# A change to a kernel

A Trainium2 kernel in Tile for eight cores. Each change is traced through the code before it is run; then its result is given, and at the end why.

## The inputs

From the reference program:

~~~python
D_MODEL = 1024
BATCH = 1
SEQ = 128
DEPTH = 2
DEC_BATCH = 1
DEC_SEQ = 1024
PAST_LEN = 128
GRID_W = 64
HEAD_DIM = 64
N_ATT_HEADS = 4
ATT_WIDTH = N_ATT_HEADS * 2 * HEAD_DIM
N_FOURIER_GROUPS = 4
FOURIER_GROUP_DIM = 64
FOURIER_WIDTH = N_FOURIER_GROUPS * FOURIER_GROUP_DIM
N_GMLP_HEADS = 4
GMLP_HEAD_DIM = 64
GMLP_WIDTH = N_GMLP_HEADS * GMLP_HEAD_DIM
CHUNK = 128
MIX_WIDTH = ATT_WIDTH + FOURIER_WIDTH + GMLP_WIDTH
IN_WIDTH = 4 * ATT_WIDTH + 2 * FOURIER_WIDTH + 3 * GMLP_WIDTH
ROPE_THETA = 10000.0
DEEPNORM_ALPHA = (2.0 * DEPTH) ** 0.25
DEEPNORM_BETA = (8.0 * DEPTH) ** -0.25
LN_EPS = 1e-5
RMS_EPS = 1e-5
BLOCK_Q = 128
kernel_name = 'hybrid_diffattn_fnet_gmlp_flow_step'
_drawn_inputs = setup_float32
def setup_float32(seed: int = 0) -> dict:
    key = jax.random.key(0)
    ks = jax.random.split(key, 20)
    f32 = jnp.float32
    def nrm(k, shape, s):
        return jax.random.normal(k, shape, f32) * s
    return {
        'x_prompt': nrm(ks[0], (BATCH, SEQ, D_MODEL), 1.0),
        'x_sample': nrm(ks[1], (DEC_BATCH, DEC_SEQ, D_MODEL), 1.0),
        'c': nrm(ks[2], (DEC_BATCH, D_MODEL), 1.0),
        'cache_k': nrm(ks[3], (DEC_BATCH, DEPTH, N_ATT_HEADS, PAST_LEN, 2 * HEAD_DIM), 1.0),
        'cache_v': nrm(ks[4], (DEC_BATCH, DEPTH, N_ATT_HEADS, PAST_LEN, 2 * HEAD_DIM), 1.0),
        'c_ctx': nrm(ks[5], (D_MODEL,), 1.0),
        'w_ada': nrm(ks[6], (DEPTH, D_MODEL, 3 * D_MODEL), D_MODEL ** -0.5),
        'b_ada': nrm(ks[7], (DEPTH, 3 * D_MODEL), 0.02),
        'w_in': nrm(ks[8], (DEPTH, D_MODEL, IN_WIDTH), D_MODEL ** -0.5),
        'w_out': nrm(ks[9], (DEPTH, MIX_WIDTH, D_MODEL), DEEPNORM_BETA * MIX_WIDTH ** -0.5),
        'lam_q1': nrm(ks[10], (DEPTH, HEAD_DIM), 0.1),
        'lam_k1': nrm(ks[11], (DEPTH, HEAD_DIM), 0.1),
        'lam_q2': nrm(ks[12], (DEPTH, HEAD_DIM), 0.1),
        'lam_k2': nrm(ks[13], (DEPTH, HEAD_DIM), 0.1),
        'subln_w': 1.0 + nrm(ks[14], (DEPTH, 2 * HEAD_DIM), 0.02),
        'fourier_w': nrm(ks[15], (DEPTH, N_FOURIER_GROUPS, FOURIER_GROUP_DIM, FOURIER_GROUP_DIM), FOURIER_GROUP_DIM ** -0.5),
        'gmlp_ws': nrm(ks[16], (DEPTH, N_GMLP_HEADS, CHUNK, CHUNK), CHUNK ** -0.5),
        'gmlp_bs': nrm(ks[17], (DEPTH, N_GMLP_HEADS, CHUNK), 0.02),
        'ln_g': 1.0 + nrm(ks[18], (DEPTH, D_MODEL), 0.02),
        'ln_b': nrm(ks[19], (DEPTH, D_MODEL), 0.02),
    }
def setup_float32(seed=0):
    import zlib
    import numpy as np
    out = dict(_drawn_inputs(seed))
    spreads = {}
    factors = {'cache_k': 6.319,
     'cache_v': 5.984,
     'lam_q1': 8.0,
     'lam_k1': 8.0,
     'lam_q2': 5.034,
     'lam_k2': 4.164,
     'subln_w': 8.0,
     'gmlp_bs': 8.0}
    for name, (base, spread) in spreads.items():
        noise = np.random.default_rng([zlib.crc32(name.encode()), seed]).standard_normal(out[name].shape)
        drawn = base * np.exp(spread * noise) if base else spread * noise
        out[name] = __import__('jax').numpy.asarray(drawn.astype(out[name].dtype))
    for name, factor in factors.items():
        out[name] = (out[name] * factor).astype(out[name].dtype)
    return out
def setup_inputs():
    return {k: jnp.asarray(v).astype(jnp.bfloat16) for k, v in setup_float32(0).items()}
~~~

## The kernel

This version passes the check below. Parts that the changes do not touch are left out, as marked.

~~~python
import math
import numpy as np
import ml_dtypes
import concourse.bass as bass
from concourse import mybir
from concourse.replica_groups import get_cc_xor_peer_info
BF = mybir.dt.bfloat16
F32 = mybir.dt.float32
I32 = mybir.dt.int32
ALU = mybir.AluOpType
ACTF = mybir.ActivationFunctionType
AX = mybir.AxisListType
G8 = [list(range(8))]
SH = ("core_a", "core_b", "hbm")
R = 144
ALPHA = 4.0 ** 0.25
EPS = 1e-5
def input_shard_spec():
    return {
        "x_prompt": (None, SH, None),
        "x_sample": (None, SH, None),
        "w_ada": (None, None, SH),
        "b_ada": (None, SH),
    }
# ... lines 25 to 35 left out
    per = np.zeros((8, 128, 288 + 2048), np.float64)
# ... lines 37 to 56 left out
def op(bank=None, after=(), since=None, cols=None, **alts):
    if "P" in alts and cols is None:
        cols = alts["P"] * 2400.0
    return bank, after, since, alts, cols
class Streams:
    LAT = 0.17
    TICK = 3.4133
    GROUPS = {"S0": ("S00", "S01", "S02"), "S1": ("S10", "S11", "S12")}
    def __init__(self, make):
        self.make = make
        self.reset()
    def reset(self, phase=0.0, prio={}):
        self.t = dict.fromkeys("PAVG", 0.0)
        self.ev = {}
        self.streams = []
        self.cur = 0.0
        self.owner = {}
        self.prio = prio
        self.phase = phase
        self.cols = {-1: 3100.0, -2: 3100.0}
        self.bank = dict.fromkeys(("z0", "z1") + self.GROUPS["S0"] + self.GROUPS["S1"], 0.0)
    def speed(self, t):
        k = int((t + self.phase) // self.TICK)
        if self.cols.get(k - 1, 0.0) < 3100.0:
            return 0.5
        return 0.8125 if self.cols.get(k - 2, 0.0) >= 3100.0 else 1.0
    def count(self, b, d, n):
        k = int((b + self.phase) // self.TICK)
        while n > 0:
            f = min(1.0, ((k + 1) * self.TICK - self.phase - b) / d) if d > 0 else 1.0
            self.cols[k] = self.cols.get(k, 0.0) + n * f
            n -= n * f
            d -= (k + 1) * self.TICK - self.phase - b
            b = (k + 1) * self.TICK - self.phase
            k += 1
            if d <= 1e-9:
                break
    def spawn(self, gen, name):
        r = next(gen, None)
        if r is not None:
            self.streams.append([gen, self.prio.get(name, 0.0), self.cur, r, name])
    def done(self, name):
        self.ev[name] = self.cur
    def free(self, tile):
        for k in self.owner.pop(id(tile))[0]:
            self.bank[k] = self.cur
    def start(self, ready, after, since):
        ts = [self.ev.get(a) if not isinstance(a, float) else a for a in after]
        return None if None in ts else max([ready if since is None else since] + ts)
    def find(self, kind, t0):
        if kind == "S":
            c = [(max(self.bank[k] for k in ks), ks) for ks in self.GROUPS.values() if all(self.bank[k] is not None for k in ks)]
            return min(c, default=None)
        c = [(max(self.bank[k], t0), (k,)) for k in ("z0", "z1") if self.bank[k] is not None]
        want = [self.start(r[2], r[3][1], r[3][2]) for r in self.streams if r[3][0] == "S"]
        if all(w is None or w > t0 + 2.5 for w in want):
            c += [(max(t, t0), (k,)) for k, t in self.bank.items() if k[0] == "S" and t is not None]
        return min(c, default=None)
# ... lines 115 to 153 left out
def kernel(tc, ins, outs):
    nc = tc.nc
    V, S, T, P, Y = nc.vector, nc.scalar, nc.tensor, nc.gpsimd, nc.sync
# ... lines 157 to 159 left out
    with tc.sbuf_pool(name="w", bufs=1) as W, tc.sbuf_pool(name="a", bufs=1) as A, \
            tc.sbuf_pool(name="t", bufs=1) as B, tc.psum_pool(name="ps", bufs=2) as PS:
        turn = [0, 0]
        OFF = {"S0": 0, "S1": 3, "z0": 6, "z1": 7}
        def bank(tag):
            n = OFF[tag[:2]] + (int(tag[2]) if len(tag) == 3 else 0)
            return PS.tile([128, 1536 if tag in ("S0", "S1") else 512], F32, tag=tag, name=tag, bufs=1, offset=2048 * n)[:]
        def shaped(a, shape, dt=F32):
            n = math.prod(shape[1:])
            a = (a if dt == F32 else a.bitcast(dt))[0:shape[0], 0:n]
            if len(shape) == 3:
                return a.rearrange("p (a b) -> p a b", a=shape[1])
            if len(shape) == 4:
                return a.rearrange("p (a b c) -> p a b c", a=shape[1], b=shape[2])
            return a
        def zt(shape=None, dt=F32):
            turn[0] ^= 1
            return shaped(bank("z%d" % turn[0]), shape or [128, 512], dt)
        def st():
            turn[1] ^= 1
            return bank("S%d" % turn[1])
        Q = Streams(bank)
        ET = mybir.EngineType
        with tc.manual_schedule(engines={ET.PE, ET.Activation, ET.DVE, ET.SP}):
            DEPTH = 3
            chain = []
            def dep(a, b, why):
                tc.add_manual_dep(a.ins, b.ins.name, mybir.DependencyInfo(mybir.DependencyClass.Sync, mybir.DependencyReason.DATA), reason=why)
            def ld(out, in_, after=None):
                i = Y.dma_start(out=out, in_=in_)
                if len(chain) >= DEPTH:
                    dep(i, chain[-DEPTH], "bounded load queue")
                if after is not None:
                    dep(i, after, "load order")
                chain.append(i)
            vr = A.tile([22, 128], BF, name="vr")
# ... lines 196 to 199 left out
            com = W.tile([128, 512], BF, name="com")
            Y.dma_start(out=com[:], in_=d_common[:, :])
            wada = [W.tile([128, 8, 384], BF, name=f"wada{l}", tag="wada") for l in range(2)]
            def load_wada(l, raw=False):
                (Y.dma_start if raw else ld)(out=wada[l][:], in_=ins["w_ada"][l].rearrange("(k p) c -> p k c", p=128))
            xr = B.tile([128, 1024], BF, name="xr", tag="xr", bufs=2)
            xc0 = A.tile([16, 1024], BF, name="xc0")
            Y.dma_start(out=xc0[:], in_=ins["x_prompt"][0])
            Y.dma_start(out=xr[:], in_=ins["x_sample"][0])
            load_wada(0, True)
            win = [{}, {}]
            def load_win(l, name, c0, n, after=None):
                if name in "kvqg" and len(name) == 1:
                    pair = "kv" if name in "kv" else "qg"
                    if pair not in win[l]:
                        win[l][pair] = W.tile([128, 8, 1024], BF, name=f"w{pair}{l}", tag=f"w{pair}")
                    o = 512 * pair.index(name)
                    t = win[l][pair][:, :, o:o + 512]
                else:
                    t = W.tile([128, 8, n], BF, name=f"w{name}{l}", tag=f"w{name}")[:]
                src = ins["w_in"][l, :, c0:c0 + n].rearrange("(k p) c -> p k c", p=128)
                for k in range(0, 8, 8 * 256 // n):
                    ld(t[:, k:k + 2048 // n, :], src[:, k:k + 2048 // n, :], after)
                win[l][name] = t
            def load_wout(l):
                t = W.tile([128, 8, 1024], BF, name=f"wout{l}", tag="wout")
                src = ins["w_out"][l].rearrange("(k p) c -> p k c", p=128)
                for k in (4, 6, 0, 2):
                    ld(t[:, k:k + 2, :], src[:, k:k + 2, :])
                win[l]["out"] = t
            load_win(0, "k", 512, 512)
            pid = Y.partition_id()
            per = W.tile([128, 288 + 2048], BF, name="per")
# ... lines 233 to 237 left out
            onesk = W.tile([128, 128], BF, name="onesk")
            V.memset(onesk[:], 1.0 / 1024)
            ones1 = W.tile([128, 128], BF, name="ones1")
            V.memset(ones1[:], 1.0)
            epsT = W.tile([128, 1], F32, name="epsT")
            V.memset(epsT[:], EPS)
            def warm(n):
                z = zt()
                for _ in range(n):
                    T.matmul(z[:], onesk[:], wz[:], start=True, stop=True)
            wz = W.tile([128, 512], BF, name="wz")
            V.memset(wz[:], 0.0)
            warm(8)
            def rsqrt(out, v, eps):
                S.activation(out, v, ACTF.Ln, bias=eps)
                S.activation(out, out, ACTF.Exp, scale=-0.5)
            def rstd_rows(src, name):
                p = src.shape[0]
                bs = B.tile([p, 2, 6], F32, tag=name + "_b", name=name + "b")
                for i in range(2):
                    V.bn_stats(bs[:, i, :], src[:, 512 * i:512 * i + 512])
                mv = B.tile([p, 2], F32, tag=name + "_m", name=name + "m")
                V.bn_aggr(mv[:], bs[:].rearrange("p a b -> p (a b)"))
                rs = B.tile([p, 1], F32, tag=name + "_r", name=name + "_r")
                rsqrt(rs[:], mv[:, 1:2], epsT[0:p, 0:1])
                return mv[:, 0:1], rs[:, 0:1]
            def norm_rows(src, st=None):
                m, rs = st or rstd_rows(src, "ln" + str(src.shape[0]))
                n = B.tile([src.shape[0], 1024], BF, tag="nrm" + str(src.shape[0]), name="nrm")
                V.tensor_scalar(n[:], src, m, rs, ALU.subtract, ALU.mult)
                return n
            def bl(t, n):
                return t.unsqueeze(2).to_broadcast([t.shape[0], t.shape[1], n])
            def bm(t, n):
                return t.unsqueeze(1).to_broadcast([t.shape[0], n, t.shape[1]])
            def norm_cols(src, out):
                sq = B.tile([128, 8, 16], BF, tag="csq", name="csq")
                hi = B.tile([128, 8, 16], BF, tag="chi", name="chi")
# ... lines 276 to 283 left out
                m = B.tile([128, 2, 16], F32, tag="cm", name="cm")
                S.copy(m[:], ps[:])
                yield
                v_ = B.tile([128, 16], F32, tag="cv_", name="cv_")
                P.tensor_tensor(v_[:], m[:, 0, :], m[:, 0, :], ALU.mult)
                P.tensor_tensor(v_[:], m[:, 1, :], v_[:], ALU.subtract)
                rs = B.tile([128, 16], F32, tag="crs", name="crs")
                rsqrt(rs[:], v_[:], epsT[:, 0:1])
                yield
                t = B.tile([128, 8, 16], F32, tag="ct", name="ct")
# ... lines 294 to 299 left out
            cT = A.tile([128, 22], F32, name="cT")
            V.tensor_copy(cT[:], cT_ps[:])
            ce = A.tile([128, 16], F32, name="ce")
# ... lines 303 to 306 left out
            sc = A.tile([128, 2, 8], BF, name="sc")
            V.tensor_mul(sc[:].rearrange("p a b -> p (a b)"), cT[:, 0:16], ce[:])
            def mod_mine(l):
                mp = zt([128, 3, 2])
                for t in range(3):
                    for k in range(8):
                        T.matmul(mp[:, t, :], wada[l][:, k, t * 128:(t + 1) * 128], sc[:, :, k], start=(k == 0), stop=(k == 7))
                mm = A.tile([128, 3, 2], F32, name=f"mm{l}")
                return mm, V.tensor_add(mm[:], mp[:], cT[:, 16 + 3 * l:19 + 3 * l].unsqueeze(2).to_broadcast([128, 3, 2]))
            def gather(dst, src, stream, pattern="R p f -> S p R f"):
                with tc.collective(replica_groups=G8, shared_outs=[dst], sems=1, stream=stream) as cc:
                    (recv,) = cc.sems
                    cc.remote_dma_broadcast_einops(dst, src, remote_sem=recv, repeat=pattern)
                    cc.wait_inc(recv, 16, acquire=[dst])
            modg = [A.tile([128, 8, 6], F32, name=f"modg{l}") for l in range(2)]
# ... lines 322 to 328 left out
            xc = B.tile([128, 8, 16], F32, tag="xc", name="xc", bufs=2)
# ... lines 330 to 333 left out
            nc0 = B.tile([128, 8, 16], F32, tag="ct", name="ct")
            V.tensor_copy(nc0[:], xcn_[:])
            def turned(n):
                zz = [shaped(bank("S0%d" % i), [128, 8, 128], BF) for i in range(2)]
                for k in range(8):
                    T.transpose(zz[k % 2][:, k // 2, :], n[:, k * 128:(k + 1) * 128], ident)
                return zz
# ... lines 341 to 347 left out
            v2 = A.tile([34, 128], BF, name="v2")
# ... lines 349 to 351 left out
            lamt = A.tile([2, 4, 64], BF, name="lamt")
            for i, n in enumerate(["lam_q1", "lam_k1", "lam_q2", "lam_k2"]):
                P.dma_start(out=lamt[:, i, :], in_=ins[n][:, :])
            ck = A.tile([128, 2, 4, 128], BF, name="ck")
            cv = W.tile([128, 2, 4, 128], BF, name="cv")
            gw = A.tile([128, 2, 4, 128], BF, name="gw")
            wf = A.tile([128, 2, 2, 128], BF, name="wf")
            V.memset(wf[:], 0.0)
            bsT = W.tile([128, 2, 2, R], BF, name="bsT")
            bsf = A.tile([128, 2, 2, 128], BF, name="bsf")
            def load_cache(l):
                ld(out=ck[:, l], in_=ins["cache_k"][0, l].rearrange("h k d -> k h d"))
                ld(out=cv[:, l], in_=ins["cache_v"][0, l].rearrange("h k d -> k h d"))
            load_cache(0)
            def load_small(l):
                ld(out=gw[:, l], in_=ins["gmlp_ws"][l].rearrange("h p q -> p h q"))
                for half in range(2):
                    ld(
                        out=wf[half * 64:half * 64 + 64, l, :, half * 64:half * 64 + 64],
                        in_=ins["fourier_w"][l].rearrange("(p h) m e -> h m p e", h=2)[half])
                    ld(
                        out=bsf[half * 64:half * 64 + 64, l, :, :],
                        in_=ins["gmlp_bs"][l].rearrange("(p h) q -> h p q", h=2)[half].unsqueeze(0).to_broadcast([64, 2, 128]))
            def load_lnp(l):
                g_ = W.tile([128, 1024], BF, name=f"gR{l}", tag="gR")
                b_ = W.tile([128, 1024], BF, name=f"bR{l}", tag="bR")
                ld(out=g_[:], in_=ins["ln_g"][l:l + 1, :].to_broadcast([128, 1024]))
                ld(out=b_[:], in_=ins["ln_b"][l:l + 1, :].to_broadcast([128, 1024]))
                return g_, b_
            RL = (("f", 2048), ("m", 2816), ("gf", 2304), ("u", 2560), ("gm", 3072))
            v2T = A.tile([128, 34], F32, name="v2T")
            nlam = W.tile([128, 2], F32, name="nlam")
            subs = W.tile([128, 2], F32, name="subs")
            lam_init = [0.8 - 0.6 * math.exp(-0.3 * l) for l in range(2)]
            ckT = W.tile([128, 2, 4, 128], BF, name="ckT")
            wsT = W.tile([128, 2, 4, 128], BF, name="wsT")
            wsTo = W.tile([128, 2, 4, 16], BF, name="wsTo")
            cw = W.tile([128, 2, 2, 2, 128], BF, name="cw")
            pidp = S.partition_id()
            TIMES = [dict(wk=0., wv=2., wq=5.3, ckl=6.7, v2=3., wf=8.7, wm=10.3, wgf=15.2, wu=16.8, wgm=21.6, wg=24.8, per=28.1, small=32.4,
                          wout=38.6, wada1=43., ck1=49.),
                     dict(wk=0., wv=0., wq=0., wf=0., wm=0., ck0=0., par=0., per=0., small=0., wout=0., wgf=0., wu=0., wgm=0., wg=0.)]
            PRIO = [dict(context=-2.41, context_kv=-2.33, f_proj=-3.0, flip0=-2.57, flip1=-2.36, flip2=-2.39, flip3=-3.0, fourier=-2.39, gate0=-2.39, gate2=-1.75, gate4=-2.36, gate6=-2.0, gateNone=-2.58, gate_row=-2.39, gmlp=-2.38, k_proj=-4.0, k_send=-4.0, keep_warm=0.05, keys0=-3.0, params0=-2.71, params_b=-2.39, prep_keys=-1.56, prep_next=0.0, q_proj=-3.61, scores0=-2.75, scores1=-2.39, scores2=-2.39, scores3=-2.1, split_rows=-2.39, tail=-2.38, v_proj=-1.8, values0=-2.34, values1=-2.39, values2=-2.38, values3=-2.39),
                    dict(context=-0.48, context_kv=-0.41, f_proj=-3.19, flip0=-1.15, flip1=-0.48, flip2=-1.18, flip3=-0.9, fourier=-0.48, gate0=-0.23, gate2=-0.48, gate4=-0.45, gate6=-0.48, gateNone=0.0, gate_row=-0.34, gmlp=-0.48, k_proj=-4.0, k_send=-4.0, keep_warm=0.6, params_b=-0.73, q_proj=-3.5, scores0=-0.48, scores1=-0.48, scores2=-0.48, scores3=-0.48, split_rows=-0.49, tail=-0.34, v_proj=-1.86, values0=-0.48, values1=-0.6, values2=-0.48, values3=-0.63)]
            def trans4(src, dst, copy=None):
                pp = zt([128, 4, 128], BF)
                for h in range(4):
                    T.transpose(pp[:, h, :], src[:, h, :], ident)
                (copy or V.tensor_copy)(dst, pp[:])
            qcp = W.tile([128, 4, 32], BF, name="qcp")
            V.memset(qcp[:], 0.0)
            idL = W.tile([128, 2, 128], BF, name="idL")
            qp = W.tile([128, 2, 4, 128], BF, name="qp")
            V.memset(qp[:], 0.0)
            for l in range(2):
# ... lines 407 to 409 left out
                s1 = B.tile([128, 8, 2], F32, tag="s1", name="s1")
                V.tensor_scalar_add(s1[:], mg[:, 8:16, :], 1.0)
                hT = B.tile([128, 8, R], BF, tag="hT", name="hT")
# ... lines 413 to 422 left out
                def proj(ps_ap, wt, col):
                    for k in range(8):
                        T.matmul(ps_ap, wt[:, k, col:col + 128], hT[:, k, :], start=(k == 0), stop=(k == 7))
                def rowproj(ps_ap, wt, c0, n):
                    for k in range(8):
                        T.matmul(ps_ap, hT[:, k, 0:128], wt[:, k, c0:c0 + n], start=(k == 0), stop=(k == 7))
                def ctxproj(ps_ap, wt, col):
                    for k in range(8):
                        T.matmul(ps_ap, wt[:, k, col:col + 128], hT[:, k, 128:R], start=(k == 0), stop=(k == 7))
                def two(s, i):
                    return s[:, 512 * i:512 * i + 288].rearrange("p (a b) -> p a b", a=2)
                Q.reset((.5, 0.)[l], PRIO[l])
                pk = B.tile([128, 576], BF, tag="pk", name="pk")
                pv = B.tile([128, 576], BF, tag="pv", name="pv")
                pf = B.tile([128, 320], BF, tag="pf", name="pf")
                vm = B.tile([128, 8, 64], BF, tag="vm", name="vm")
                ksb = B.tile([128, 4, R], BF, tag="ksb", name="ksb")
                t1 = B.tile([128, 4, 128], BF, tag="rk1", name="rk1")
                t2 = B.tile([128, 4, 128], BF, tag="rk2", name="rk2")
                qsb = B.tile([128, 4, R], BF, tag="qsb", name="qsb")
                q1 = B.tile([128, 4, 128], F32, tag="rq1", name="rq1")
                q2 = B.tile([128, 4, 128], F32, tag="rq2", name="rq2")
                kall = W.tile([128, 8, 576], BF, name="kall", tag="kall")
                vall = W.tile([128, 8, 576], BF, name="vall", tag="vall")
                fall = W.tile([128, 8, 320], BF, name="fall", tag="fall")
                def k_proj(i):
# ... lines 449 to 467 left out
                    V.tensor_add(pk[:, 256 * i:256 * i + 256].rearrange("p (a b) -> p a b", a=2), t1[:, sl], t2[:, sl])
                    Q.done(("k", i))
                def k_send():
                    yield op(A=.15, after=[("k", 0), ("k", 1)])
                    S.copy(pk[:, 512:576].rearrange("p (a b) -> p a b", a=4), ksb[:, :, 128:R])
                    gather(kall[:], pk[:], "k")
                    Q.ev["kall"] = Q.cur + (8., 6.)[l]
                def q_proj(i):
                    z_ = yield op("z", P=1.0, after=["wq"])
                    z = shaped(z_, [128, 2, R])
                    sl = slice(2 * i, 2 * i + 2)
                    for j in range(2):
                        proj(z[:, j, :], w["q"], (2 * i + j) * 128)
                    t0 = Q.cur
                    yield op(A=.3)
                    S.activation(qsb[:, sl, :], z, ACTF.Copy, scale=0.125)
                    sw_ = yield op("z", P=.12)
                    sw = shaped(sw_, [128, 2, 128])
                    T.matmul(sw, perm, qsb[:, sl, 0:128], start=True, stop=True)
                    ts = Q.cur
                    yield op(since=t0, V=.34)
                    V.scalar_tensor_tensor(q1[:, sl, :], z[:, :, 0:128], 0.125, bm(cosT, 2), ALU.mult, ALU.mult)
                    Q.free(z_)
                    yield op(since=ts, V=.34)
                    V.tensor_mul(q2[:, sl], sw, bm(sinT, 2))
                    Q.free(sw_)
                    t0 = Q.cur
                    for m in range(2):
                        ms = slice(64 * m, 64 * m + 64)
                        e = yield op(since=t0, V=.34)
                        EG[e].tensor_tensor(qp[ms, m, sl], q1[ms, sl], q2[ms, sl], ALU.add)
                    Q.done(("q", i))
                def v_proj():
# ... lines 501 to 509 left out
                    yield op(V=.13)
                    V.tensor_copy(pv[:, 512:576], z2[:, 0:64])
                    Q.free(z2)
                    gather(vall[:], pv[:], "v")
                    Q.ev["vall"] = Q.cur + (10., 6.)[l]
                def f_proj():
                    z = yield op("z", P=1.8, after=["wf", "wm"])
                    rowproj(z[:, 0:256], w["f"], 0, 256)
                    rowproj(z[:, 256:512], w["m"], 0, 256)
                    t0 = Q.cur
                    z2 = yield op("z", P=.45, cols=512.)
                    for t in range(4):
                        wt = w["f"] if t < 2 else w["m"]
                        ctxproj(z2[:, 16 * t:16 * t + 16], wt, (t % 2) * 128)
                    yield op(since=t0, A=.27)
                    S.copy(pf[:, 0:256], z[:, 0:256])
                    yield op(V=.13)
                    V.tensor_copy(pf[:, 256:320], z2[:, 0:64])
                    Q.free(z2)
                    gather(fall[:], pf[:], "f")
                    Q.ev["fall"] = Q.cur + (10., 7.)[l]
                    yield op(A=.27)
                    S.copy(vm[:, 0:4, :].rearrange("p a b -> p (a b)"), z[:, 256:512])
                    Q.free(z)
                    Q.done("fvm")
                def params0():
                    z_ = yield op("z", P=.06, cols=34., after=["v2"])
                    v2p = shaped(z_, [128, 34], BF)
                    T.transpose(v2p, v2[:], ident[0:34, 0:34])
# ... lines 539 to 542 left out
                    ones2 = A.tile([2, 128], F32, name="ones2")
                    V.memset(ones2[:], 1.0)
                    yield op(V=.15)
                    lp = A.tile([2, 2, 64], F32, name="lp")
                    V.tensor_mul(lp[:], lamt[:, 0::2, :], lamt[:, 1::2, :])
                    yield op(V=.15)
                    ls = A.tile([2, 2], F32, name="ls")
# ... lines 550 to 553 left out
                    nl = A.tile([2, 1], F32, name="nl")
                    V.tensor_sub(nl[:], ls[:, 1:2], ls[:, 0:1])
                    yield op(V=.07)
                    i2 = A.tile([2, 2], F32, name="i2")
# ... lines 558 to 567 left out
                    Q.free(z_)
                    Q.done("par")
                def keys0():
                    yield op(V=.0, after=["ckl"])
                    yield from tr4(ck[:, 0], ckT[:, 0])
                    Q.done("ck0")
                if l == 0:
                    for nme, c0 in RL:
                        load_win(0, nme, c0, 256)
                    load_win(0, "g", 1536, 512)
                    ld(per[:, 288:], per_src[:, 288:])
                    load_small(0)
                    load_wout(0)
                    gR, bR = load_lnp(0)
                    load_wada(1)
                    for nme, c0, n in (("k", 512, 512), ("v", 1024, 512)):
                        load_win(1, nme, c0, n)
                    load_cache(1)
                    load_small(1)
                    load_win(1, "q", 0, 512)
                    for nme, c0 in RL:
                        load_win(1, nme, c0, 256)
                    load_win(1, "g", 1536, 512)
                sg = B.tile([128, 8, R], BF, tag="sg", name="sg")
                uT = B.tile([128, 2, R], BF, tag="uT", name="uT")
                mT = B.tile([128, 8, R], BF, tag="mT", name="mT")
                gB = B.tile([128, 1024], BF, tag="gB", name="gB")
                CP = {"A": S.copy, "V": V.tensor_copy, "G": P.tensor_copy}
                EG = {"V": V, "G": P}
                def gates(*jobs):
                    for name, wt, c0, a, tag in jobs:
# ... lines 599 to 609 left out
                        zs = B.tile([128, 2, R], F32, tag={"a": "zsa", "b": "zsb", "c": "ksb", "d": "pk"}[tag], name="zs")
# ... lines 611 to 613 left out
                        e = B.tile([128, 2, R], F32, tag={"a": "tha", "b": "thb", "c": "qsb", "d": "pv"}[tag], name="th")
# ... lines 615 to 623 left out
                def scores(h, m):
# ... lines 625 to 629 left out
                    ng = B.tile([128, 1], F32, tag="ls_g", name="ng", bufs=8)
                    V.tensor_reduce(ng[:], s[:, 0:1152], axis=AX.X, op=ALU.max, negate=True)
                    yield op(A=1.2, after=[("aT", 0, j0) for j0 in (0, 5) if h == 3])
                    pe = B.tile([128, 1152], BF, tag="ls_p%d%d" % (h % 3, m), name="pe")
                    sm = B.tile([128, 1], F32, tag="ls_m", name="sm", bufs=8)
# ... lines 635 to 638 left out
                def flip(h, aT, j0, n):
                    tp = yield op("z", P=.055 * n)
                    tb = tp.bitcast(BF)
                    for j in range(n):
                        T.transpose(tb[:, 128 * j:128 * j + 128], probs[h, 1][0][:, (j0 + j) * 128:(j0 + j + 1) * 128], ident)
                    e = yield op(A=.055 + .106 * n, V=.065 + .067 * n)
                    CP[e](aT[:, j0:j0 + n, :], tb[:, 0:128 * n].rearrange("p (a b) -> p a b", a=n))
                    Q.free(tp)
                    Q.done(("aT", h, j0))
                def weights(s0, s1_, tag, bufs):
                    yield op(V=.08)
                    r1 = B.tile([128, 1], F32, tag=tag + "_r", name="r1", bufs=bufs)
                    V.reciprocal(r1[:], s1_[:])
                    yield op(V=.22)
                    d = B.tile([128, 128], BF, tag=tag + "_d", name="d1", bufs=bufs)
                    V.tensor_scalar(d[:], idL[:, l, :], s0[:, 0:1], r1[:, 0:1], ALU.mult, ALU.mult)
                    return d
                def rms(o_ps, s0, tag, bufs):
                    e_ = B.tile([128, 1], F32, tag=tag + "_e", name="e_", bufs=bufs)
                    P.tensor_scalar(e_[:], s0[:], s0[:, 0:1], 128.0 * EPS, ALU.mult, ALU.mult)
                    yield op(A=.26)
                    junk = B.tile([128, 128], BF, tag=tag + "_j", name="junk", bufs=2)
                    ss = B.tile([128, 1], F32, tag=tag + "_s", name="ss", bufs=bufs)
                    S.activation(junk[:], o_ps, ACTF.Square, accum_out=ss[:])
                    yield op(A=.19)
                    S.activation(ss[:], ss[:], ACTF.Ln, bias=e_[:, 0:1])
                    yield op(A=.10)
                    S.activation(ss[:], ss[:], ACTF.Exp, scale=-0.5)
                    return ss
                def values(h):
# ... lines 669 to 680 left out
                    aT = B.tile([128, 9, 128], BF, tag="aT%d" % (h % 2), name="aT")
# ... lines 682 to 691 left out
                    osb = B.tile([128, 128], BF, tag="osb", name="osb", bufs=4)
# ... lines 693 to 699 left out
                    Q.free(tp)
                    Q.done(("mT", h))
                kcf = B.tile([128, 4, 8, 16], BF, tag="kcf", name="kcf")
                zcf = B.tile([128, 4, 8, 16], BF, tag="zcf", name="zcf")
                vc = B.tile([128, 512], BF, tag="vc", name="vc")
                kc = B.tile([128, 4, 128], BF, tag="kc", name="kc")
                def tr4(src, dst):
                    z_ = yield op("z", P=.3)
                    z = shaped(z_, [128, 4, 128], BF)
                    for t in range(4):
                        T.transpose(z[:, t, :], src[:, t].rearrange("p r i -> p (r i)") if len(src.shape) == 4 else src[:, t], ident)
                    e = yield op(A=.48, V=.35)
                    CP[e](dst, z)
                    Q.free(z_)
                def norm_cols(src, out):
                    t0 = Q.cur
                    yield op(A=.16)
                    hi = B.tile([128, 8, 16], BF, tag="chi", name="chi")
                    S.copy(hi[:], src)
                    yield op(since=t0, G=.38)
                    sq = B.tile([128, 8, 16], BF, tag="csq", name="csq")
# ... lines 721 to 727 left out
                    m = B.tile([128, 2, 16], F32, tag="cm", name="cm")
# ... lines 729 to 731 left out
                    v_ = B.tile([128, 16], F32, tag="cv_", name="cv_")
# ... lines 733 to 737 left out
                    rs = B.tile([128, 16], F32, tag="crs", name="crs")
# ... lines 739 to 742 left out
                    t = B.tile([128, 8, 16], F32, tag="ct", name="ct")
# ... lines 744 to 748 left out
                def context(xc, last):
# ... lines 750 to 757 left out
                    xa = B.tile([128, 8, 16], F32, tag="xa", name="xa")
                    P.tensor_scalar(xa[:], xc[:], ALPHA, 0.0, ALU.mult, ALU.add)
                    pr = []
                    for m in range(2):
# ... lines 762 to 768 left out
                        ng = B.tile([128, 1], F32, tag="cs_g", name="ng", bufs=2)
                        V.tensor_reduce(ng[:], z[:, 0:128], axis=AX.X, op=ALU.max, negate=True)
                        yield op(A=.35)
                        pe = B.tile([128, 128], BF, tag="cs_p", name="pe", bufs=2)
                        sm = B.tile([128, 1], F32, tag="cs_m", name="sm", bufs=2)
# ... lines 774 to 782 left out
                    aTc = B.tile([128, 128], BF, tag="aTc", name="aTc")
# ... lines 784 to 790 left out
                    oc = B.tile([128, 128], BF, tag="oc", name="oc")
# ... lines 792 to 806 left out
                    rc = B.tile([128, 8, 16], F32, tag="rc", name="rc")
# ... lines 808 to 814 left out
                    xn = B.tile([128, 8, 16], F32, tag="xc", name="xc", bufs=2)
# ... lines 816 to 823 left out
                    xb = B.tile([128, 8, 16], BF, tag="xb", name="xb")
# ... lines 825 to 830 left out
                    xp_sb = B.tile([16, 1024], BF, tag="nrm16", name="xp_sb")
                    S.copy(xp_sb[:], xo2)
                    Q.free(z)
                    xp_all = W.tile([16, 8, 1024], BF, name="xp_all", tag="wqg")
                    gather(xp_all[:], xp_sb[:], "p")
                    Y.dma_start(out=outs[0][0].rearrange("(r p) f -> p r f", p=16), in_=xp_all[:])
                def context_kv():
                    yield op(V=.0, after=["zcf"])
                    yield from tr4(zcf, vc[:].rearrange("p (a b) -> p a b", a=4))
                    Q.done("vc")
                    yield from tr4(kcf, kc[:])
                    Y.dma_start(out=outs[3][0, l].rearrange("h k d -> k h d"), in_=vc[:].rearrange("p (h d) -> p h d", h=4))
                    Y.dma_start(out=outs[2][0, l].rearrange("h k d -> k h d"), in_=kc[:])
                fc = B.tile([128, 256], BF, tag="fc", name="fc")
                def split_rows():
                    yield op(G=.55, after=["fall"])
                    zf_ = B.tile([128, 4, 8, 16], BF, tag="zfc", name="zfc")
                    P.tensor_copy(zf_[:], fall[:, :, 256:320].rearrange("p r (t i) -> p t r i", t=4))
                    z_ = yield op("z", P=.3)
                    zp = shaped(z_, [128, 512], BF)
                    for t in range(4):
                        T.transpose(zp[:, 128 * t:128 * t + 128], zf_[:, t].rearrange("p r i -> p (r i)"), ident)
                    yield op(A=.27)
                    S.copy(vm[:, 4:8, :].rearrange("p a b -> p (a b)"), zp[:, 256:512])
                    Q.done("vm")
                    yield op(A=.27)
                    S.copy(fc[:], zp[:, 0:256])
                    Q.free(z_)
                    Q.done("fc")
                def fourier():
# ... lines 861 to 866 left out
                    zf = B.tile([128, 2, 2, R], BF, tag="zf", name="zf")
# ... lines 868 to 883 left out
                def gmlp():
                    yield op(A=.5, after=["vm", "fvm", ("q", 0), ("q", 1)])
                    vsq = B.tile([128, 8, 64], F32, tag="rq2", name="vsq")
                    S.activation(vsq[:], vm[:], ACTF.Square)
                    vs = B.tile([128, 8], F32, tag="vs", name="vs")
                    vq = B.tile([128, 8], F32, tag="vq", name="vq")
# ... lines 890 to 897 left out
                    vt = B.tile([128, 8], F32, tag="vt", name="vt")
# ... lines 899 to 905 left out
                    vn = B.tile([128, 8, 64], BF, tag="vn", name="vn")
                    vd = B.tile([128, 8, 64], F32, tag="rq2", name="vd")
# ... lines 908 to 918 left out
                    gt_ = B.tile([128, 2, R], BF, tag="gt_", name="gt_")
# ... lines 920 to 926 left out
                def gate_row():
                    gd = B.tile([128, 8, 128], BF, tag="rq1", name="gd")
                    yield op(G=2.8, after=[("q", 0), ("q", 1)])
                    for k in range(8):
                        P.tensor_scalar(gd[:, k, :], ident, mg[:, 16 + k, 0:1], 1.0, ALU.mult, ALU.mult)
                    for i in range(2):
                        gp = yield op("z", P=.22)
                        T.matmul(gp[:], ones1[:], gd[:, 4 * i:4 * i + 4, :], start=True, stop=True)
                        e = yield op(A=.48, V=.6)
                        CP[e](gB[:, 512 * i:512 * i + 512], gp[:])
                        Q.free(gp)
                    Q.done("gB")
# ... lines 939 to 958 left out
                def tail():
# ... lines 960 to 967 left out
                    rr = B.tile([128, 1024], F32, tag="rr", name="rr")
                    bs = B.tile([128, 2, 6], F32, tag="lnr_b", name="lnrb")
# ... lines 970 to 990 left out
                    mv = B.tile([128, 2], F32, tag="lnr_m", name="lnrm")
# ... lines 992 to 994 left out
                    rs = B.tile([128, 1], F32, tag="lnr_r", name="lnr_r")
                    S.activation(rs[:], mv[:, 1:2], ACTF.Ln, bias=epsT[:, 0:1])
                    yield op(A=.1)
                    S.activation(rs[:], rs[:], ACTF.Exp, scale=-0.5)
                    t1_ = Q.cur
                    for i in range(2):
                        yield op(since=t0, V=.6)
                        V.scalar_tensor_tensor(rr[:, sl[i]], rr[:, sl[i]], mv[:, 0:1], gR[:, sl[i]], ALU.subtract, ALU.mult)
                        ts[i] = Q.cur
                    xn = B.tile([128, 1024], BF, tag="xr", name="xr", bufs=2)
                    for i in range(2):
                        yield op(since=max(ts[i], t1_), V=.6)
                        V.scalar_tensor_tensor(xn[:, sl[i]], rr[:, sl[i]], rs[:, 0:1], bR[:, sl[i]], ALU.mult, ALU.add)
                        ts[i] = Q.cur
                    xrn.append(xn)
                    if l == 0:
                        bs = B.tile([128, 2, 6], F32, tag="ln128_b", name="ln128b")
# ... lines 1012 to 1015 left out
                        mv = B.tile([128, 2], F32, tag="ln128_m", name="ln128m")
                        V.bn_aggr(mv[:], bs[:].rearrange("p a b -> p (a b)"))
                        yield op(A=.19)
                        rs = B.tile([128, 1], F32, tag="ln128_r", name="ln128_r")
# ... lines 1020 to 1022 left out
                        n = B.tile([128, 1024], BF, tag="nrm128", name="nrm")
# ... lines 1024 to 1029 left out
                def keep_warm():
                    while "end" not in Q.ev:
                        z = yield op("z", P=.22)
                        if "end" not in Q.ev:
                            T.matmul(z, onesk[:], wz[:], start=True, stop=True)
                        Q.free(z)
                def prep_next():
                    z_ = yield op("z", P=.3, cols=50.0, after=["wada1"])
                    mp = shaped(z_, [128, 3, 2])
                    for t in range(3):
                        for k in range(8):
                            T.matmul(mp[:, t, :], wada[1][:, k, t * 128:(t + 1) * 128], sc[:, :, k], start=(k == 0), stop=(k == 7))
                    yield op(V=.1)
                    m1 = A.tile([128, 3, 2], F32, name="mm1")
                    V.tensor_add(m1[:], mp, cT[:, 19:22].unsqueeze(2).to_broadcast([128, 3, 2]))
                    Q.free(z_)
                    gather(modg[1][:], m1[:].rearrange("p a b -> p (a b)"), "m")
                def prep_keys():
                    yield op(V=.0, after=["ck1"])
                    yield from tr4(ck[:, 1], ckT[:, 1])
# ... lines 1050 to 1069 left out
                if l == 0:
                    nc0, nrm = xcn[1], xrn[1]
                    gR, bR = load_lnp(1)
                    load_wout(1)
            xs_all = W.tile([128, 8, 1024], BF, name="xs_all", tag="wkv")
# ... lines 1075 to 1090 left out
~~~

## The check

Each version is built for the chip and then run in the instruction-level simulator with its race detector on. The run must end, and the outputs must be finite and agree with the reference within bounds. A version can fail by a data race, a semaphore race, a deadlock, NaN or inf, wrong values, a read of memory that it has not written, or a refusal by the build. The simulator fills memory that was never written with NaN and refuses most reads of bytes that still belong to an earlier tile. Tile gives a tile its slot at its first write; tiles of one tag take their slots in the order in which the code first writes them, while other ready work may be reordered; a deadlock over slots is found when the kernel is built.

## Change 1, to the kernel above

~~~diff
--- before.py
+++ after.py
@@ -208,7 +208,7 @@
             Y.dma_start(out=xr[:], in_=ins["x_sample"][0])
             load_wada(0, True)
             win = [{}, {}]
-            def load_win(l, name, c0, n, after=None):
+            def load_win(l, name, c0, n, after=None, small=None):
                 if name in "kvqg" and len(name) == 1:
                     pair = "kv" if name in "kv" else "qg"
                     if pair not in win[l]:
@@ -220,12 +220,14 @@
                 src = ins["w_in"][l, :, c0:c0 + n].rearrange("(k p) c -> p k c", p=128)
                 for k in range(0, 8, 8 * 256 // n):
                     ld(t[:, k:k + 2048 // n, :], src[:, k:k + 2048 // n, :], after)
+                    for _ in range(2):
+                        next(small or iter(()), None)
                 win[l][name] = t
-            def load_wout(l):
+            def load_wout(l, after=None):
                 t = W.tile([128, 8, 1024], BF, name=f"wout{l}", tag="wout")
                 src = ins["w_out"][l].rearrange("(k p) c -> p k c", p=128)
                 for k in (4, 6, 0, 2):
-                    ld(t[:, k:k + 2, :], src[:, k:k + 2, :])
+                    ld(t[:, k:k + 2, :], src[:, k:k + 2, :], after)
                 win[l]["out"] = t
             load_win(0, "k", 512, 512)
             pid = Y.partition_id()
@@ -364,14 +366,19 @@
                 ld(out=cv[:, l], in_=ins["cache_v"][0, l].rearrange("h k d -> k h d"))
             load_cache(0)
             def load_small(l):
-                ld(out=gw[:, l], in_=ins["gmlp_ws"][l].rearrange("h p q -> p h q"))
                 for half in range(2):
                     ld(
                         out=wf[half * 64:half * 64 + 64, l, :, half * 64:half * 64 + 64],
                         in_=ins["fourier_w"][l].rearrange("(p h) m e -> h m p e", h=2)[half])
+                    yield
+                ld(out=gw[:, l], in_=ins["gmlp_ws"][l].rearrange("h p q -> p h q"))
+                yield
+                for half in range(2):
                     ld(
                         out=bsf[half * 64:half * 64 + 64, l, :, :],
                         in_=ins["gmlp_bs"][l].rearrange("(p h) q -> h p q", h=2)[half].unsqueeze(0).to_broadcast([64, 2, 128]))
+                    if half == 0:
+                        yield
             def load_lnp(l):
                 g_ = W.tile([128, 1024], BF, name=f"gR{l}", tag="gR")
                 b_ = W.tile([128, 1024], BF, name=f"bR{l}", tag="bR")
@@ -388,9 +395,9 @@
             wsTo = W.tile([128, 2, 4, 16], BF, name="wsTo")
             cw = W.tile([128, 2, 2, 2, 128], BF, name="cw")
             pidp = S.partition_id()
-            TIMES = [dict(wk=0., wv=2., wq=5.3, ckl=6.7, v2=3., wf=8.7, wm=10.3, wgf=15.2, wu=16.8, wgm=21.6, wg=24.8, per=28.1, small=32.4,
-                          wout=38.6, wada1=43., ck1=49.),
-                     dict(wk=0., wv=0., wq=0., wf=0., wm=0., ck0=0., par=0., per=0., small=0., wout=0., wgf=0., wu=0., wgm=0., wg=0.)]
+            TIMES = [dict(wk=0., wv=3.1, wq=6.3, ckl=8.5, v2=3., wf=12., wm=14., wgf=15.8, wu=17.4, wgm=18.9, wg=25., per=28., small=26.,
+                          wout=36.5, wada1=40.5, ck1=48.),
+                     dict(wk=0., wv=0., wq=0., wf=0., wm=0., ck0=0., par=0., per=0., small=0., wout=28., wgf=0., wu=2., wgm=4., wg=8.)]
             PRIO = [dict(context=-2.41, context_kv=-2.33, f_proj=-3.0, flip0=-2.57, flip1=-2.36, flip2=-2.39, flip3=-3.0, fourier=-2.39, gate0=-2.39, gate2=-1.75, gate4=-2.36, gate6=-2.0, gateNone=-2.58, gate_row=-2.39, gmlp=-2.38, k_proj=-4.0, k_send=-4.0, keep_warm=0.05, keys0=-3.0, params0=-2.71, params_b=-2.39, prep_keys=-1.56, prep_next=0.0, q_proj=-3.61, scores0=-2.75, scores1=-2.39, scores2=-2.39, scores3=-2.1, split_rows=-2.39, tail=-2.38, v_proj=-1.8, values0=-2.34, values1=-2.39, values2=-2.38, values3=-2.39),
                     dict(context=-0.48, context_kv=-0.41, f_proj=-3.19, flip0=-1.15, flip1=-0.48, flip2=-1.18, flip3=-0.9, fourier=-0.48, gate0=-0.23, gate2=-0.48, gate4=-0.45, gate6=-0.48, gateNone=0.0, gate_row=-0.34, gmlp=-0.48, k_proj=-4.0, k_send=-4.0, keep_warm=0.6, params_b=-0.73, q_proj=-3.5, scores0=-0.48, scores1=-0.48, scores2=-0.48, scores3=-0.48, split_rows=-0.49, tail=-0.34, v_proj=-1.86, values0=-0.48, values1=-0.6, values2=-0.48, values3=-0.63)]
             def trans4(src, dst, copy=None):
@@ -401,6 +408,7 @@
             qcp = W.tile([128, 4, 32], BF, name="qcp")
             V.memset(qcp[:], 0.0)
             idL = W.tile([128, 2, 128], BF, name="idL")
+            kvs = []
             qp = W.tile([128, 2, 4, 128], BF, name="qp")
             V.memset(qp[:], 0.0)
             for l in range(2):
@@ -471,7 +479,7 @@
                     yield op(A=.15, after=[("k", 0), ("k", 1)])
                     S.copy(pk[:, 512:576].rearrange("p (a b) -> p a b", a=4), ksb[:, :, 128:R])
                     gather(kall[:], pk[:], "k")
-                    Q.ev["kall"] = Q.cur + (8., 6.)[l]
+                    Q.ev["kall"] = Q.cur + (6., 8.)[l]
                 def q_proj(i):
                     z_ = yield op("z", P=1.0, after=["wq"])
                     z = shaped(z_, [128, 2, R])
@@ -511,7 +519,8 @@
                     V.tensor_copy(pv[:, 512:576], z2[:, 0:64])
                     Q.free(z2)
                     gather(vall[:], pv[:], "v")
-                    Q.ev["vall"] = Q.cur + (10., 6.)[l]
+                    Q.ev["vall"] = max(Q.cur + 8., Q.ev["kall"] + (8., 4.)[l])
+                    Q.done("vsent")
                 def f_proj():
                     z = yield op("z", P=1.8, after=["wf", "wm"])
                     rowproj(z[:, 0:256], w["f"], 0, 256)
@@ -523,11 +532,14 @@
                         ctxproj(z2[:, 16 * t:16 * t + 16], wt, (t % 2) * 128)
                     yield op(since=t0, A=.27)
                     S.copy(pf[:, 0:256], z[:, 0:256])
-                    yield op(V=.13)
-                    V.tensor_copy(pf[:, 256:320], z2[:, 0:64])
+                    yield op(V=.13, after=["vsent"])
+                    i_ = V.tensor_copy(pf[:, 256:320], z2[:, 0:64])
                     Q.free(z2)
                     gather(fall[:], pf[:], "f")
-                    Q.ev["fall"] = Q.cur + (10., 7.)[l]
+                    Q.ev["fall"] = max(Q.cur + 6., Q.ev["vall"] + 2.5)
+                    if l == 1:
+                        load_wout(1, i_)
+                        lnp.append(load_lnp(1))
                     yield op(A=.27)
                     S.copy(vm[:, 0:4, :].rearrange("p a b -> p (a b)"), z[:, 256:512])
                     Q.free(z)
@@ -574,16 +586,15 @@
                 if l == 0:
                     for nme, c0 in RL:
                         load_win(0, nme, c0, 256)
-                    load_win(0, "g", 1536, 512)
+                    load_win(0, "g", 1536, 512, small=load_small(0))
                     ld(per[:, 288:], per_src[:, 288:])
-                    load_small(0)
                     load_wout(0)
-                    gR, bR = load_lnp(0)
+                    lnp = [load_lnp(0)]
                     load_wada(1)
-                    for nme, c0, n in (("k", 512, 512), ("v", 1024, 512)):
-                        load_win(1, nme, c0, n)
+                    small = load_small(1)
+                    load_win(1, "k", 512, 512, small=small)
+                    load_win(1, "v", 1024, 512, small=small)
                     load_cache(1)
-                    load_small(1)
                     load_win(1, "q", 0, 512)
                     for nme, c0 in RL:
                         load_win(1, nme, c0, 256)
@@ -701,8 +712,8 @@
                     Q.done(("mT", h))
                 kcf = B.tile([128, 4, 8, 16], BF, tag="kcf", name="kcf")
                 zcf = B.tile([128, 4, 8, 16], BF, tag="zcf", name="zcf")
-                vc = B.tile([128, 512], BF, tag="vc", name="vc")
-                kc = B.tile([128, 4, 128], BF, tag="kc", name="kc")
+                vc = B.tile([128, 512], BF, tag="vc%d" % l, name="vc")
+                kc = B.tile([128, 4, 128], BF, tag="kc%d" % l, name="kc")
                 def tr4(src, dst):
                     z_ = yield op("z", P=.3)
                     z = shaped(z_, [128, 4, 128], BF)
@@ -839,8 +850,11 @@
                     yield from tr4(zcf, vc[:].rearrange("p (a b) -> p a b", a=4))
                     Q.done("vc")
                     yield from tr4(kcf, kc[:])
-                    Y.dma_start(out=outs[3][0, l].rearrange("h k d -> k h d"), in_=vc[:].rearrange("p (h d) -> p h d", h=4))
-                    Y.dma_start(out=outs[2][0, l].rearrange("h k d -> k h d"), in_=kc[:])
+                    kvs.append((vc, kc))
+                    if l == 1:
+                        for i in range(2):
+                            Y.dma_start(out=outs[3][0, i].rearrange("h k d -> k h d"), in_=kvs[i][0][:].rearrange("p (h d) -> p h d", h=4))
+                            Y.dma_start(out=outs[2][0, i].rearrange("h k d -> k h d"), in_=kvs[i][1][:])
                 fc = B.tile([128, 256], BF, tag="fc", name="fc")
                 def split_rows():
                     yield op(G=.55, after=["fall"])
@@ -997,6 +1011,7 @@
                     yield op(A=.1)
                     S.activation(rs[:], rs[:], ACTF.Exp, scale=-0.5)
                     t1_ = Q.cur
+                    gR, bR = lnp[l]
                     for i in range(2):
                         yield op(since=t0, V=.6)
                         V.scalar_tensor_tensor(rr[:, sl[i]], rr[:, sl[i]], mv[:, 0:1], gR[:, sl[i]], ALU.subtract, ALU.mult)
@@ -1069,8 +1084,6 @@
                 xr = xrn[0]
                 if l == 0:
                     nc0, nrm = xcn[1], xrn[1]
-                    gR, bR = load_lnp(1)
-                    load_wout(1)
             xs_all = W.tile([128, 8, 1024], BF, name="xs_all", tag="wkv")
             with tc.collective(replica_groups=G8, shared_outs=[xs_all[:]], sems=7, stream="x") as cc:
                 for arm in tc.SwitchCoreId([ET.Pool], n=128):
~~~

### Trace

1. Hunks in order, no judgement yet.
 - `load_win` gains `small`; after each chunk load it calls `next(small or iter(()), None)` twice.
 - `load_wout` gains `after`, passed to `ld` (tag `wout`).
 - `load_small` becomes a generator and its loads are reordered: `wf`, `gw`, `bsf`.
 - `TIMES` gets new numbers for the schedule model.
 - `kvs = []` is added.
 - `k_send`, `v_proj` and `f_proj` get new modelled arrival times, and an event `vsent`.
 - `f_proj` keeps its copy as `i_`; at layer 1 it calls `load_wout(1, i_)` and `load_lnp(1)`.
 - Layer-0 load list: `load_small(0)` is driven by the `g` load, `load_small(1)` by `k` and `v` of layer 1; `lnp` is a list.
 - `vc` and `kc` get tags per layer; all four cache outputs are issued at layer 1.
 - `tail` reads `gR, bR = lnp[l]`; the loads at the end of layer 0 are removed.

2. Does the generator run to its end for layer 0? Its body in order: `ld` of `wf` half 0, yield; `wf` half 1, yield; `gw`, yield; `bsf` half 0, then `if half == 0: yield`; `bsf` half 1, end. That is five loads and four yields. Call 1 of `next` issues `wf` half 0, call 2 `wf` half 1, call 3 `gw`, call 4 `bsf` half 0. The load of `bsf` half 1 needs a fifth call.

3. How many calls does layer 0 make? `load_win(0, "g", 1536, 512, small=load_small(0))` has n = 512. The loop is `range(0, 8, 8 * 256 // n)`, step 2048 // 512 = 4, so k = 0 and k = 4: two trips. Each trip runs `for _ in range(2)`, which makes 2 × 2 = 4 calls. The first trip issues `wf` half 0 and half 1; the last trip issues `gw` and `bsf` half 0. The generator is then suspended at its fourth yield. The object was created inside the argument list and bound to no other name, so nothing resumes it. The removed line `load_small(0)` was the former complete call.

4. Which bytes does that leave out? The missing load has half = 1: `bsf[64:128, 0, :, :]`, 64 partitions by 2 by 128 bf16 elements, for heads 1 and 3 of layer 0. Does another printed line write them? `bsf = A.tile([128, 2, 2, 128], BF, name="bsf")` has no memset after it; the only memset beside it is `V.memset(wf[:], 0.0)`. `load_small(1)` writes `bsf[..., 1, ...]`, the other layer index. No printed line writes the upper half of layer 0.

5. Are these bytes read? `bsT` is `[128, 2, 2, R]`, the bias over all 128 partitions, with R = 144; `bsf` is the only bias source loaded in that shape. The lines that copy `bsf` into `bsT` and use it in `gmlp` are among those left out. The biases of four heads sit as two halves of 64 partitions by two pairs, and without the upper half two heads have no bias. A tile whose only purpose is that bias is read on all its partitions, so the read of partitions 64 to 127 of layer 0 meets bytes nobody wrote.

6. Layer 1 by the same count: `small` is passed to the `k` and `v` loads, each n = 512 and two trips, so 8 calls. Five finish the body, and the remaining three return the default None. `bsf[64:128, 1]` is loaded. The fault is confined to layer 0.

7. Do the other `load_win` calls break? With `small=None`, `None or iter(())` gives an empty iterator and `next` returns None. This closes.

8. `load_wout(1, i_)`: can it deadlock? Each `ld` on SP waits for the load three back and for `i_`, a VectorE copy in `f_proj` of layer 1. That copy needs `z2`, which needs `hT` and the `f` and `m` weights of layer 1. Those weight loads are issued earlier, in the layer-0 list, so SP does not stand in front of its own producer. The `wout` slot of layer 0 is released by layer-0 readers, traced before. No cycle appears.

9. `win[1]["out"]` and `lnp[1]` are now set during `f_proj` of layer 1. Could a reader be traced first? The model gives `wout=28.` there, while `f_proj` has priority -3.19 and its weights time 0. `tail` reads `lnp[l]` at its end, well after `fall` is needed. The `run` body is left out, but the times are far apart.

10. Does `vsent` block? `f_proj` holds `z` and `z2` while waiting for it, and `v_proj` also needs banks. At layer 1 `f_proj` may go first. `find("z")` also offers the S banks when no S request is ready within 2.5 of `t0`; scores need `kall`, which is 8 after the send, so `v_proj` can take S banks. `v_proj` also reads `Q.ev["kall"]`, set by `k_send` at priority -4.0, ahead of `v_proj` at -1.86. Parts of `run` are left out, so this stays a small residual risk.

11. `vc%d` and `kc%d`: the layer-0 tiles must live until the layer-1 output DMAs. Their tags differ from layer 1's, so no slot is reused. Growth is 1024 + 1024 = 2048 bytes per partition; the total cannot be formed. Both entries of `kvs` are appended before the layer-1 loop indexes 0 and 1. This closes.

12. `gR0` and `gR1` share tag `gR`; the second's first write is traced after the layer-0 `tail` that reads the first, so the tile's dependencies order them. This closes.

13. Weighing: the lost fifth call is certain on every schedule, since it is fixed by Python counting at build time. The forecast is that the layer-0 bias is read from `bsf` partitions 64 to 127, which were never written. NaN in the outputs would be the consequence, but the read of unwritten memory is met first. The scheduling risks in steps 9 and 10 rank below it.

Verdict before the run: it reads memory that it has not written, or goes out of bounds (chance of passing: 4 in 100).

### Result

The version read memory that it had not written, or went out of bounds.

~~~text
concourse.bass_interp.WorkerFailure: Worker process crashed during simulation: 1 (exit code 1), 2 (exit code 1), 4 (exit code 1), 5 (exit code 1), 7 (exit code 1)
Worker 1 raised RuntimeError: Attempt to read data for sbuf tensor bsf_268 (id: 42) accessed memory that's partially uninitialized
(The other workers' errors are in this exception's `raised`, and on stderr.)
~~~

## Trying a fix

Steps 2 to 4 found it: the message's `bsf_268` is the tile `bsf`, partially uninitialized because four `next` calls leave its layer-0 half 1 unloaded. The generator must end within four calls; dropping its last `yield` does this for both layers.

~~~diff
--- before.py
+++ after.py
@@ -378,6 +378,4 @@
                         out=bsf[half * 64:half * 64 + 64, l, :, :],
                         in_=ins["gmlp_bs"][l].rearrange("(p h) q -> h p q", h=2)[half].unsqueeze(0).to_broadcast([64, 2, 128]))
-                    if half == 0:
-                        yield
             def load_lnp(l):
                 g_ = W.tile([128, 1024], BF, name=f"gR{l}", tag="gR")
~~~

The fourth call now resumes after `gw`, issues both `bsf` loads and ends, so partitions 64 to 127 of layer 0 are written. Layer 1 makes eight calls and needs four. No tile grows. The failing version was built, so its slots and bank model held; one more load in the SP chain should hardly disturb them. What remains is a race or wrong value in the later layer-1 loads, which the first fault may have hidden. Chance of passing: 87 in 100.

The patched version passed the check.

The run confirms that four calls now issue all five loads of layer 0, with values within bounds; the patched version was not run on a chip. The patch cures the fault. It gives up one interleaving: in layer 1 the load of `bsf` half 1 used to follow the first chunk of `v` and now precedes it. Draining the generator after the `g` load of layer 0 would mend it too.

## Why change 1 failed

By the rules of Python, a generator runs only as far as `next` drives it, and one that nobody holds is dropped where it stands. Before the change the plain call `load_small(0)` ran the whole body. By the code a chip would be harmed: the `gmlp_bs` values of two heads of layer 0 never reach SBUF, so stale bytes would stand in for them (not run).

The trace in hindsight. The forecast was right, and steps 2 to 4 decided it. Step 6's count of eight calls for layer 1 also holds.

Step 5 inferred the read, since the lines that use `bsf` are left out; the message confirms that such a read exists. Step 9 leaned on modelled times and step 10 on the partly omitted `run`. The patched version keeps the lines of both steps and passed, so their doubts did not fail the check there.

To carry over. When a plain function of loads becomes a generator advanced by another loop, count the `next` calls that each caller makes, trip by trip, against the number of yields, plus one where a load follows the last yield, because whatever follows the last reached yield is silently never issued.
